# A change to a kernel

A Trainium2 kernel in raw Bass. Each change is traced through the code before it is run; then its result is given, and at the end why.

## The inputs

From the reference program:

~~~python
D_MODEL = 1024
BATCH = 1
SEQ = 256
DEPTH = 2
N_MEM = 256
EPS = 1e-6
NEG_INF = -1e30
Q_BLOCK = 128
DIFF_HEADS = 8
DIFF_QK_DIM = 64
DIFF_V_DIM = 2 * DIFF_QK_DIM
DIFF_QK_WIDTH = 2 * DIFF_HEADS * DIFF_QK_DIM
DIFF_WIDTH = DIFF_HEADS * DIFF_V_DIM
DIL_GROUPS = ((128, 1), (512, 4), (2048, 16))
N_DIL_GROUPS = len(DIL_GROUPS)
DIL_HEADS = 4
DIL_HEAD_DIM = 128
DIL_WIDTH = DIL_HEADS * DIL_HEAD_DIM
DIL_QKV_WIDTH = N_DIL_GROUPS * DIL_WIDTH
MEM_HEADS = 4
MEM_HEAD_DIM = 128
MEM_WIDTH = MEM_HEADS * MEM_HEAD_DIM
N_BRANCH = 3
REL_BUCKETS = 32
REL_MAX_DIST = 1024
N_BIAS_HEADS = DIFF_HEADS + N_DIL_GROUPS * DIL_HEADS
IN_SIZES = (DIFF_QK_WIDTH, DIFF_QK_WIDTH, DIFF_WIDTH, DIFF_WIDTH,
            DIL_QKV_WIDTH, DIL_QKV_WIDTH, DIL_QKV_WIDTH, DIL_WIDTH,
            MEM_WIDTH, MEM_WIDTH, N_BRANCH * D_MODEL)
N_IN = sum(IN_SIZES)
DEPTH_2 = 4
N_MIXERS = 3
HEAD_DIM = 64
RMS_EPS = 1e-6
SWA_Q_HEADS = D_MODEL // HEAD_DIM
SWA_KV_HEADS = SWA_Q_HEADS // 4
def setup_inputs(seed=0):
    out = dict(first_inputs(seed))
    for name, value in second_inputs(seed + 1).items():
        if name != "x":
            out[name + "_2"] = value
    return out
def setup_inputs(seed=0):
    import zlib
    import numpy as np
    out = dict(_drawn_inputs(seed))
    spreads = {}
    factors = {'g_norm': 3.313,
     'g_mem': 8.0,
     'swa_sinks_2': 8.0,
     'gla_b_gate_2': 5.036,
     'gla_head_norm_2': 5.271}
    for name, (base, spread) in spreads.items():
        noise = np.random.default_rng([zlib.crc32(name.encode()), seed]).standard_normal(out[name].shape)
        drawn = base * np.exp(spread * noise) if base else spread * noise
        out[name] = __import__('jax').numpy.asarray(drawn.astype(out[name].dtype))
    for name, factor in factors.items():
        out[name] = (out[name] * factor).astype(out[name].dtype)
    return out
~~~

## The kernel

This version passes the check below. Parts that the changes do not touch are left out, as marked.

~~~python
import math
from contextlib import ExitStack
import numpy as np
import concourse.bass as bass
from concourse import mybir
F32 = mybir.dt.float32
F32R = mybir.dt.float32r
ALU = mybir.AluOpType
ACT = mybir.ActivationFunctionType
AXX = mybir.AxisListType.X
P = 128
D = 1024
# ... lines 13 to 27 left out
def constants():
# ... lines 29 to 50 left out
    mk = np.zeros((P, 8, P), np.float32)
# ... lines 52 to 69 left out
class Q:
    def __init__(self, key):
        self.key, self.n, self.ops, self.seen = key, 0, [], {}
    def wait(self, *toks):
        for t in toks:
            if t is None:
                continue
            if isinstance(t, list):
                self.wait(*t)
                continue
            k, v = t
            if self.seen.get(k, 0) < v:
                self.seen[k] = v
                self.ops.append(("wait", k, v))
    def do(self, fn, *waits, inc=True):
        self.wait(*waits)
# ... lines 86 to 90 left out
    def dma(self, out, in_, key, count, *waits):
        self.wait(*waits)
        self.ops.append(("dma", out, in_, key))
        return (key, count)
    def mm(self, out, lhsT, rhs, start, stop, *waits, inc=False, skip=False):
        return self.do(lambda e: e.matmul(out, lhsT, rhs, start=start, stop=stop, skip_group_check=skip),
                       *waits, inc=inc)
    def tr(self, out, in_, ident, *waits, inc=False):
        return self.do(lambda e: e.transpose(out, in_, ident), *waits, inc=inc)
    def act(self, out, in_, func, *waits, bias=0.0, scale=1.0, accum=None):
        return self.do(lambda e: e.activation(out, in_, func, bias=bias, scale=scale, accum_out=accum), *waits)
    def copy(self, out, in_, *waits):
        return self.do(lambda e: e.tensor_copy(out, in_), *waits)
    def tt(self, out, a, b, op, *waits):
        return self.do(lambda e: e.tensor_tensor(out, a, b, op), *waits)
    def ts(self, out, a, s1, s2, op0, op1, *waits):
        if s2 is None:
            return self.do(lambda e: e.tensor_scalar(out, a, s1, None, op0), *waits)
        return self.do(lambda e: e.tensor_scalar(out, a, s1, s2, op0, op1), *waits)
    def stt(self, out, a, s, b, op0, op1, *waits):
        return self.do(lambda e: e.scalar_tensor_tensor(out=out, in0=a, scalar=s, in1=b, op0=op0, op1=op1), *waits)
    def red(self, out, in_, op, *waits, negate=False):
        return self.do(lambda e: e.tensor_reduce(out, in_, AXX, op, negate=negate), *waits)
    def recip(self, out, in_, *waits):
        return self.do(lambda e: e.reciprocal(out, in_), *waits)
    def memset(self, ap, v, *waits):
        return self.do(lambda e: e.memset(ap, v), *waits)
NRAW = 6
NSPL = 5
LOOK = 3
def program(nc, I, C, out):
    pe, sc, ve, po, sp = Q("pe"), Q("sc"), Q("ve"), Q("po"), Q("sp")
    with ExitStack() as ctx:
        def sb(name, shape, dt=F32):
            return ctx.enter_context(nc.sbuf_tensor(name, shape, dt))
        sems = {k: ctx.enter_context(nc.semaphore("s_" + k)) for k in ("pe", "sc", "ve", "po")}
# ... lines 127 to 130 left out
        whi = sb("whi", [P, NSPL, 2, 512], F32R)
        wlo = sb("wlo", [P, NSPL, 2, 512], F32R)
        X = sb("X", [P, 2, D])
        class TA:
# ... lines 135 to 139 left out
            def write(self, b0, nb, toks):
                for b in range(b0, b0 + nb):
                    self.tok[b] = toks
            def waits(self, b0, nb):
                return [t for b in range(b0, b0 + nb) for t in self.free[b]]
        HT, OT = TA("HT"), TA("OT")
# ... lines 146 to 151 left out
        mod = sb("mod", [P, 192])
# ... lines 153 to 161 left out
        GB = [ctx.enter_context(nc.psum_tensor(f"G{i}", [P, 512], F32)) for i in range(4)]
        AB = [ctx.enter_context(nc.psum_tensor(f"A{i}", [P, 2, 512], F32)) for i in range(2)]
# ... lines 164 to 174 left out
        gfree = [[] for _ in range(4)]
# ... lines 176 to 182 left out
        class Blk:
# ... lines 184 to 194 left out
            def release(self, toks):
                for j in range(self.k, self.k + self.n):
                    pbusy[j] = False
                    pfree[j] = list(toks)
# ... lines 199 to 207 left out
        pend, live, place = [], [None] * 2, list(slots)
        def halve():
            assert not busy()
            place[:] = [Half(s, k) for s in slots for k in range(2)]
            live[:] = [None] * 4
        def whole():
            assert not busy()
            for s in slots:
                hs = [h for h in place if h.j // 2 == s.j]
                s.ps_free, s.S_free, s.W_free = ([t for h in hs for t in free_of(h)[i]] for i in range(3))
            place[:] = slots
# ... lines 219 to 235 stand in the diff
            while True:
                fits = any(not any(pbusy[k:k + n]) for k in range(NB - n + 1))
                if fits and (pbusy.count(False) >= n + 4 or not busy()):
                    return Blk(n)
                if not busy():
                    raise MemoryError(f"{n} of " + "".join("#" if b else "." for b in pbusy))
                step()
        def drain(cond):
            while not cond():
                if not busy():
                    raise MemoryError("".join("#" if b else "." for b in pbusy))
                step()
        def cseg(w, r0, nk, segs):
            res, at = [], 0
            for c0, n in segs:
                res.append((at, n, w[r0:r0 + nk * P, c0:c0 + n].rearrange("(c p) n -> p c n", p=P)))
# ... lines 252 to 331 left out
        stream = list(full_plan())
# ... lines 333 to 336 left out
        spl_free = [[] for _ in range(NSPL)]
        state = {"piece": 0, "half": 0}
        halves = []
        adaq = []
        acc_blk = {}
        def fetch():
            i = state["piece"]
            state["piece"] += 1
            kind, key, segs = stream[i]
            r = i % NRAW
            rw = raw[:, r, :, :]
            for at, n, src in segs:
                if at == "dn":
                    dst = rw.rearrange("p (c a) n -> p c (a n)", a=2)
                else:
                    dst = rw[:, :, at:at + n]
# ... lines 353 to 365 left out
            else:
# ... lines 367 to 371 left out
                for c in range(4):
# ... lines 373 to 375 left out
                    else:
                        t = ve.stt(b.a, rw[:, c, :], cc, b.a, ALU.mult, ALU.add, ld, t or b.tok)
                    b.tok = [t]
                raw_free[r] = [t]
                if k == 1:
                    adaq.append((l, u, b))
        def ada_sums():
            while adaq:
                l, u, b = adaq.pop(0)
                g = gbank()
                for n in range(4):
                    t = pe.mm(GB[g][:, n:n + 1], b.a[:, n * P:n * P + P], ones[:, :], True, True,
                              gfree[g], b.tok, tconst, inc=(n == 3))
                b.release([t])
                m = l * 48 + u * 4
                tv = ve.tt(mod[:, m:m + 4], GB[g][:, 0:4], adb[:, m:m + 4], ALU.add, t, tadb)
                gfree[g] = [tv]
                mod_tok[l] = tv
        mod_tok = {}
        def take(key):
            while len(halves) < LOOK + 1 and state["piece"] < len(stream):
                fetch()
            k, s, t = halves.pop(0)
            assert k == key, (k, key)
            return s, t
        def gemm(A, b0, key, K, modes, evac):
            gs = [gbank(), gbank()]
            nk = K // P
            for kk in range(0, nk, 2):
                s, wt = take(key)
                pe.wait(wt, [t for b in range(b0 + kk, b0 + kk + 2) for t in A.tok[b]])
                if kk == 0:
                    pe.wait(gfree[gs[0]])
                    if modes != "TT":
                        pe.wait(gfree[gs[1]])
                todo = []
                for i in range(2):
                    kc, kb = kk + i, b0 + kk + i
                    fst, lst = kc == 0, kc == nk - 1
                    if modes == "TT":
                        for t in range(2):
                            o = GB[gs[t]][:, :]
# ... lines 418 to 421 left out
                    else:
                        for hf in range(2):
                            for q in range(2):
                                o = GB[gs[hf]][:, q * 256:q * 256 + 256]
                                if modes[hf] == "F":
                                    c = hf * 256 + q * P
                                    a = (whi[:, s, i, c:c + P], wlo[:, s, i, c:c + P])
                                    w = (A.hi[:, kb, :], A.lo[:, kb, :])
                                else:
                                    a = (A.hi[:, kb, q * P:q * P + P], A.lo[:, kb, q * P:q * P + P])
                                    w = (whi[:, s, i, hf * 256:hf * 256 + 256],
                                         wlo[:, s, i, hf * 256:hf * 256 + 256])
                                f = fst and q == 0
                                todo += [(hf, o, a[0], w[0], f, False), (hf, o, a[0], w[1], False, False),
                                         (hf, o, a[1], w[0], False, lst)]
                if modes == "TT":
                    todo.sort(key=lambda z: z[0])
                second = False
                for n, (bk, o, a, w, f, e) in enumerate(todo):
# ... lines 441 to 453 stand in the diff
            return t
        def load(eng, name, dst, src, *waits):
            sem(name)
            return eng.dma(dst, src, name, 16, *waits)
        memb = mk_blk(8)
        tmem = load(sp, "mem0", memb.a.rearrange("p (t d) -> p t d", t=2),
                    I["mem"][0].rearrange("(t p) d -> p t d", p=P), memb.w)
        tx = load(sp, "x", X[:, :, :], I["x"][0].rearrange("(t p) d -> p t d", p=P))
        vrows = mk_blk(1)
        vr = vrows.a[:, 0:P]
        tid = load(sp, "id", ident[:, :], C["ident"])
# ... lines 465 to 467 left out
        def vload(dst, src, *w):
            nonlocal_n[0] += 16
            return sp.dma(dst, src, "vr", nonlocal_n[0], *w)
# ... lines 471 to 478 left out
        COL = dict(g_norm=0, g_mem=16, gain=32, c=96, head=104, g_final=106, f_norm=114)
# ... lines 480 to 491 left out
        t1 = ve.memset(ones[:, :], 1.0)
        t2 = ve.memset(mhalf[:, :], -0.5)
# ... lines 494 to 497 left out
        gfree[g] = [tcols]
# ... lines 499 to 504 left out
        gfree[g] = [tadb]
# ... lines 506 to 525 left out
        t2 = ve.tt(btb.a[0:20, :], GB[g][0:20, :], dmk, ALU.add, t, tdm)
        gfree[g] = [t2]
# ... lines 528 to 534 left out
        for i in range(6):
            sem(f"bias{i}")
# ... lines 537 to 544 left out
        def rstd_of(ss, n, mult, *w):
# ... lines 546 to 548 left out
            t = po.tt(r, ms, mhalf[:, 0:n], ALU.pow, t, tconst)
            return r, t
        def squares(src, stok):
            jb = mk_blk(8)
            ss = smc(4)
            ts_ = [sc.act(jb.a[:, n * 512:n * 512 + 512], src[:, n // 2, (n % 2) * 512:(n % 2) * 512 + 512],
                          ACT.Square, stok, jb.w, accum=ss[:, n:n + 1]) for n in range(4)]
            jb.release(ts_)
            return ss, ts_
        def rstd2(ss, *w):
            s2 = smc(2)
            sv = ss.rearrange("p (t u) -> p t u", u=2)
            t = ve.tt(s2, sv[:, :, 0], sv[:, :, 1], ALU.add, *w)
            return rstd_of(s2, 2, 1.0 / D, t)
        def diag_rstd(ss, stok):
            r, tr_ = rstd2(ss, stok)
            db = mk_blk(1)
            db.tok = [ve.ts(db.a[:, t * P:t * P + P], ident[:, :], r[:, t:t + 1], None, ALU.mult, None, tr_, tid, db.w)
# ... lines 567 to 573 stand in the diff
                    for t in range(2):
                        kc = 2 * b + i
                        o = GB[g][:, i * 256 + t * P:i * 256 + t * P + P]
                        if diag is None:
                            tk = pe.tr(o, src[:, t, kc * P:kc * P + P], ident[:, :], stok, gfree[g], tid,
                                       inc=(i == 1 and t == 1))
# ... lines 580 to 610 stand in the diff
            return [t1, t2]
        def exps(S, ap_list, nm, sums, *w):
            for n, a in enumerate(ap_list):
                t = sc.act(a, a, ACT.Exp, *w, bias=nm[:, n:n + 1], accum=sums[:, n:n + 1])
            return t
        def diff_head(l, h, qb, kb, vb, hs):
            def task(sl):
                j = h % 4
                q = qb.a.rearrange("p (m b c) -> p m b c", m=2, b=2)
                k = kb.a.rearrange("p (m b c) -> p m b c", m=2, b=2)
                p0 = 64 * (j % 2)
                vv = vb.a.rearrange("p (t e) -> p t e", t=2)[:, :, j * P:j * P + P]
                r, tb = get_bias(sl, 0, h)
                yield
                for t in range(2):
                    for m in range(2):
                        tk = pe.mm(sl.ps[:, t, m * 256:m * 256 + 256], q[p0:p0 + 64, m, j // 2, t * P:t * P + P],
                                   k[p0:p0 + 64, m, j // 2, :], True, True, qb.tok, kb.tok, sl.ps_free,
                                   inc=(t == 1 and m == 1))
                yield
                S = sl.S[:, 0:1024].rearrange("p (t m k) -> p t m k", t=2, m=2)
                for t in range(2):
                    bt = bias_t[:, r, 128 - 128 * t:384 - 128 * t].unsqueeze(1).to_broadcast([P, 2, 256])
                    tv = ve.stt(S[:, t], sl.ps[:, t, :].rearrange("p (m k) -> p m k", m=2), 0.125, bt,
# ... lines 635 to 688 left out
        def dil_head(l, hh, blk, st):
            def task(sl):
# ... lines 691 to 693 left out
                for t in range(2):
# ... lines 695 to 699 left out
                    S = sl.S[:, 0:768].rearrange("p (g k) -> p g k", g=3)
                    psf = sl.ps[:, :, :].rearrange("p a b -> p (a b)")
                    for gi in range(3):
                        r, tb = bs[gi]
                        tv = ve.stt(S[:, gi, :], psf[:, gi * 256:gi * 256 + 256], 128 ** -0.5,
# ... lines 705 to 715 left out
                    for n in range(6):
                        tk = pe.tr(psf[:, n * P:n * P + P], sl.S[:, n * P:n * P + P], ident[:, :], t1, tv,
                                   inc=(n == 5))
# ... lines 719 to 733 left out
                OT.write(b, 1, split_ps(OT.hi[:, b, :], OT.lo[:, b, :], tmp.a, OT.waits(b, 1), t1))
# ... lines 735 to 740 left out
        def mem_head(l, h, B, st):
            def task(sl):
# ... lines 743 to 750 left out
                S = sl.S[:, 0:512].rearrange("p (t k) -> p t k", t=2)
# ... lines 752 to 754 left out
                for t in range(2):
                    te = sc.act(S[:, t, :], p2[:, t, :], ACT.Exp, tn, sl.S_free, bias=nm2[:, t:t + 1],
                                scale=128 ** -0.5, accum=su[:, t:t + 1])
# ... lines 758 to 779 left out
                OT.write(h, 1, split_ps(OT.hi[:, h, :], OT.lo[:, h, :], tmp.a, OT.waits(h, 1), t1))
# ... lines 781 to 786 left out
        def ev_copy(blk, view):
            def f(g, ps, t):
                tc = sc.act(view(g), ps[:, :], ACT.Copy, t, blk.w)
                blk.tok = blk.tok + [tc]
                return [tc]
            return f
        def quad(b, g):
            return b.a[:, g * 512:g * 512 + 512]
# ... lines 795 to 803 left out
        def layer1(l):
# ... lines 805 to 812 left out
            gm = cols[:, COL["g_mem"] + 8 * l:COL["g_mem"] + 8 * l + 8]
# ... lines 814 to 827 left out
            st = {"n": 0}
# ... lines 829 to 863 left out
            def gate_of(i, u):
                gb = mk_blk(4)
# ... lines 866 to 871 left out
            def y_of(key, A, b0, K, u, gb, first):
                last = []
                def ev(g, ps, t):
                    m = mg[:, g, u * 512:u * 512 + 512]
                    if first:
                        tv = ve.stt(m, quad(gb, g), 1.0, ps[:, :], ALU.add, ALU.mult, t, gb.tok, merged.w)
                        mtok[(g, u)] = tv
                    else:
                        tv = ve.stt(quad(gb, g), quad(gb, g), 1.0, ps[:, :], ALU.add, ALU.mult, t, gb.tok)
# ... lines 881 to 886 left out
            for u in range(2):
                gb = gate_of(2, u)
                drain(lambda: sts[0]["n"] == 4)
                y_of(("ym", l, u), OT, 0, 512, u, gb, True)
            V = []
            for hf in range(2):
                qb, kb, vb, gb = mk_blk(4), mk_blk(4), mk_blk(4), mk_blk(4)
# ... lines 894 to 897 left out
                gemm(HT, 0, ("diff", l, hf, 3), D, "TT",
                     lambda g, ps, t, gb=gb: silu2(quad(gb, g), ps[:, :], t, gb))
# ... lines 900 to 902 left out
            drain(lambda: all(s["n"] == 2 for s in sts[1:]))
            for u in range(2):
                gb = gate_of(1, u)
                y_of(("yb", l, u), OT, 4, 512, u, gb, False)
            gbs = [gate_of(0, u) for u in range(2)]
            drain(lambda: not busy())
            for hf in range(2):
                vb, gb, hs = V[hf]
# ... lines 911 to 920 left out
            for u in range(2):
                def ev(g, ps, t):
                    tmp = mk_blk(2)
                    xs = X[:, g, u * 512:u * 512 + 512]
                    tv = ve.tt(xs, ps[:, :], xs, ALU.add, t, xtok)
# ... lines 926 to 932 left out
        class Sub:
# ... lines 934 to 936 left out
            def write(self, b, n, t):
                self.A.write(self.b0 + b, n, t)
            def waits(self, b, n):
                return self.A.waits(self.b0 + b, n)
        def bcast(c0, src, stok):
            b = mk_blk(4)
            for hf in range(2):
                g = gbank()
                for n in range(4):
                    c = c0 + hf * 4 + n
                    t = pe.mm(GB[g][:, n * P:n * P + P], src[:, c:c + 1].to_broadcast([P, P]), ident[:, :], True, True,
                              stok, gfree[g], inc=(n == 3))
                tv = sc.act(b.a[:, hf * 512:hf * 512 + 512], GB[g][:, :], ACT.Copy, t, b.w)
                gfree[g] = [tv]
                b.tok = b.tok + [tv]
            return b
        def final_norm(c0, dst):
            gb = bcast(c0, cols, tcols)
# ... lines 955 to 977 left out
        def softmax_pv2(sl, t, S3, wd, tv, tn, nm, pv, ob, hp):
            nk = t + 1
            K = nk * P
# ... lines 981 to 988 left out
            for kc in range(nk):
                for n in range(2):
                    tk = pe.tr(sl.ps[:, (kc * 2 + n) * P:(kc * 2 + n) * P + P], S3[:, n, kc * P:kc * P + P],
                               ident[:, :], t2, inc=(kc == nk - 1 and n == 1))
            sl.S_free = [tk]
            yield
            tw = sc.act(sl.W[:, 0:2 * K], sl.ps[:, 0:2 * K], ACT.Copy, tk, sl.W_free)
            yield
            W = sl.W.rearrange("p (k n q) -> p k n q", k=2, n=2)
            r0 = 64 * hp
            tk = pv(sl.ps[r0:r0 + 64, 0:256].rearrange("p (n q) -> p n q", n=2), W, nk, tw)
            sl.W_free = [tk]
            yield
            tt_ = split_ps(OT.hi[r0:r0 + 64, ob:ob + 2, t * P:t * P + P], OT.lo[r0:r0 + 64, ob:ob + 2, t * P:t * P + P],
                           sl.ps[r0:r0 + 64, 0:256].rearrange("p (n q) -> p n q", n=2), OT.waits(ob, 2), tk)
            for b in (ob, ob + 1):
                OT.tok[b] = OT.tok[b] + tt_
# ... lines 1006 to 1012 stand in the diff
            snk = cb.a[:, 512:528]
            trp = load(po, f"rp{l}", cb.a[:, 0:256], C["rope"], cb.w)
            tms = load(po, f"ms{l}", msk, C["swamask"], cb.w)
            tsk = load(po, f"sk{l}", snk, I["swa_sinks_2"][j].unsqueeze(0).to_broadcast([P, 16]), cb.w)
            modulated(l, 0)
            def rope_bank(ps, t, dst, nh, tb, blk):
                tmp = Blk(2)
                x = ps[:, 0:nh * 64].rearrange("p (h a b) -> p h a b", a=2, b=32)
                d = dst[:, 0:nh * 64].rearrange("p (h a b) -> p h a b", a=2, b=32)
# ... lines 1022 to 1024 left out
                t1 = ve.tt(d, x, c, ALU.mult, tb, trp, blk.w)
                t2 = ve.tt(m, x[:, :, ::-1, :], s, ALU.mult, tb, trp, tmp.w)
                t3 = po.tt(dst[:, 0:nh * 64], dst[:, 0:nh * 64], tmp.a[:, 0:nh * 64], ALU.add, t1, t2)
                tmp.release([t3])
                return t2, t3
            kvb = mk_blk(4)
            def ev_kv(g, ps, t):
                t2, t3 = rope_bank(ps, g, kvb.a[:, g * 512:g * 512 + 256], 4, t, kvb)
                t4 = sc.act(kvb.a[:, g * 512 + 256:g * 512 + 512], ps[:, 256:512], ACT.Copy, t, t2, kvb.w)
# ... lines 1034 to 1039 stand in the diff
                g = gbank()
                for n in (2 * n2, 2 * n2 + 1):
                    for t in range(2):
                        for dup in range(2):
                            c = (n % 2) * 256 + t * P
                            tk = pe.mm(GB[g][64 * dup:64 * dup + 64, c:c + P],
                                       kvb.a[:, t * 512 + n * 64:t * 512 + n * 64 + 64], ident[:, :], True, True,
                                       kvb.tok, gfree[g], inc=(n % 2 == 1 and t == 1 and dup == 1), skip=True)
                tc = sc.act(kT.a[:, n2 * 512:n2 * 512 + 512], GB[g][:, :], ACT.Copy, tk, kT.w)
                gfree[g] = [tc]
                kT.tok = kT.tok + [tc]
            st = {"n": 0, "t": []}
            qTs = []
            halve()
            for b in range(8):
                OT.tok[b] = []
            def heads(kv, hp, t, qT):
                def task(sl):
                    q = qT.a.rearrange("p (n c) -> p n c", n=4)
                    K = (t + 1) * P
# ... lines 1060 to 1066 left out
                    mk = msk[:, 256 - K:256].unsqueeze(1).to_broadcast([P, 2, K])
# ... lines 1068 to 1072 left out
                    def pv(o, W, nk, tw):
                        for kc in range(nk):
                            v = kvb.a[:, kc * 512 + 256 + kv * 64:kc * 512 + 256 + kv * 64 + 64]
                            tk = pe.mm(o, v, W[:, kc], kc == 0, kc == nk - 1, tw, kvb.tok, inc=(kc == nk - 1),
                                       skip=True)
# ... lines 1078 to 1082 left out
            for u in range(2):
# ... lines 1084 to 1089 left out
                qT = mk_blk(4)
# ... lines 1091 to 1106 left out
            drain(lambda: not busy())
# ... lines 1108 to 1111 left out
        def logsig(z, n, ztok, tmp):
# ... lines 1113 to 1115 left out
            return ve.stt(z, z, 0.0, tmp, ALU.min, ALU.subtract, t)
        def narrow(w, name):
            wb = mk_blk(1)
            src = wb.a[:, 0:P].rearrange("p (c n) -> p c n", n=16)
            tl = load(po, name, src, w.rearrange("(c p) n -> p c n", p=P), wb.w)
            t1 = sc.act(w16h[:, :, :], src, ACT.Copy, tl, w16_free)
            t2 = ve.tt(w16l[:, :, :], src, w16h[:, :, :].bitcast(F32), ALU.subtract, t1, w16_free)
            wb.release([t2])
            g = gbank()
            for t in range(2):
                for kc in range(8):
                    a = (HT.hi[:, kc, t * P:t * P + P], HT.lo[:, kc, t * P:t * P + P])
                    o = GB[g][:, t * 16:t * 16 + 16]
                    pe.wait(t1, t2, HT.tok[kc], gfree[g])
                    pe.mm(o, a[0], w16h[:, kc, :], kc == 0, False, skip=True)
                    pe.mm(o, a[0], w16l[:, kc, :], False, False, skip=True)
                    tk = pe.mm(o, a[1], w16h[:, kc, :], False, kc == 7, skip=True, inc=(kc == 7))
            w16_free[:] = [tk]
# ... lines 1134 to 1141 stand in the diff
            gfree[g] = [tc]
            g = gbank()
            for t in range(2):
                tk = pe.tr(GB[g][0:16, t * P:t * P + P], ab_.a[:, t * 16:t * 16 + 16], ident[:, :], tc, gfree[g],
                           inc=(t == 1))
            aT = mk_blk(1)
            ta = ve.copy(aT.a[0:16, :], GB[g][0:16, 0:256], tk, aT.w)
            gfree[g] = [ta]
            ab_.release([tk])
            wg, bgt = mk_blk(2), mk_blk(2)
            tw = load(po, "wgu", wg.a[0:16, :], I["gla_w_gate_up_2"][0], wg.w)
            tb = load(po, "bgt", bgt.a, I["gla_b_gate_2"].to_broadcast([P, 512]), bgt.w)
            la = mk_blk(4)
            tl = []
            tmp = mk_blk(2)
            for t in range(2):
                g = gbank()
                tk = pe.mm(GB[g][:, :], aT.a[0:16, t * P:t * P + P], wg.a[0:16, :], True, True, ta, tw, gfree[g],
                           inc=True)
                z = la.a[:, t * 512:t * 512 + 512]
                t1 = ve.tt(z, GB[g][:, :], bgt.a, ALU.add, tk, tb, la.w, tmp.w)
                gfree[g] = [t1]
                tl.append(logsig(z, 512, t1, tmp.a))
                tmp.w = [tl[-1]]
# ... lines 1166 to 1178 stand in the diff
                def task(sl):
                    q = qT.a[:, h * 256:h * 256 + 256]
                    k = kT.a[:, h * 256:h * 256 + 256]
                    psf = sl.ps[:, :, :].rearrange("p a b -> p (a b)")
                    ps8 = psf.rearrange("p (n c) -> p n c", n=8)
                    S8 = sl.S[:, 0:1024].rearrange("p (n c) -> p n c", n=8)
                    E = sl.S[:, 0:1024]
                    W = sl.W
                    kc0 = W[:, 1280:1536]
                    for t in range(2):
                        yield
                        for hf in range(2):
                            if hf == 0:
                                tk = pe.mm(sl.ps[:, 0, :], la.a[:, t * 512 + h * P:t * 512 + h * P + P],
                                           dec.a[:, 0:512], True, True, la.tok, td, sl.ps_free)
                            else:
                                pe.mm(sl.ps[:, 1, 0:384], la.a[:, t * 512 + h * P:t * 512 + h * P + P],
# ... lines 1196 to 1212 left out
                        for n in range(8):
                            lh, rh = (KE[:, n, :], S8[:, n, :]) if n < 7 else (kt, qt)
                            tk = pe.mm(ps8[:, n, :], lh, rh, True, True, t1, t2, tw01 if t == 1 else None,
                                       inc=(n == 7))
# ... lines 1217 to 1223 left out
                    wt = [t1, tr_, tw01]
                    yield
                    vb = V[h // 2]
# ... lines 1227 to 1253 left out
                    st["t"].append(t4)
                return task
            for h in range(2):
                pend.append(head(h))
            gemm(HT, 0, ("gla", l, 2), D, "TT", ev_copy(V[0], lambda g: quad(V[0], g)))
            gemm(HT, 0, ("gla", l, 3), D, "TT", ev_copy(V[1], lambda g: quad(V[1], g)))
            gemm(HT, 0, ("gla", l, 4), D, "TT", lambda g, ps, t: silu2(quad(R[0], g), ps[:, :], t, R[0]))
            gemm(HT, 0, ("gla", l, 5), D, "TT", lambda g, ps, t: silu2(quad(R[1], g), ps[:, :], t, R[1]))
            for h in range(2, 4):
                pend.append(head(h))
            drain(lambda: not busy())
            for b in V + [qT, kT, la, dec, mk]:
                b.release(st["t"])
            hn = cols[:, COL["head"]:COL["head"] + 2]
            for i in range(2):
                rel = to_T(R[i].a.rearrange("p (t e) -> p t e", t=2), st["t"], Sub(OT, 4 * i), scol=hn, ctok=tcols,
                           nk=4, hn=True)
# ... lines 1271 to 1278 stand in the diff
            cb = mk_blk(3)
            cum, msk = cb.a[:, 0:512], cb.a[:, 512:768]
            tcm = load(po, "cum", cum, C["cum"], cb.w)
            tmk = load(po, "fm", msk, C["foxmask"], cb.w)
            tbf = load(po, "bf", bf[:, 0:16], I["fox_b_f_2"].to_broadcast([P, 16]), fb.w)
            for t in range(2):
                t1 = ve.tt(z[:, t * 16:t * 16 + 16], GB[g][:, t * 16:t * 16 + 16], bf[:, 0:16], ALU.add, tk, tbf, fb.w)
            gfree[g] = [t1]
            tz = logsig(z, 32, t1, tp)
            lq = fb.a[:, 96:128]
            g = gbank()
            for t in range(2):
                for jj in range(t + 1):
                    tk = pe.mm(GB[g][:, t * 16:t * 16 + 16], cum[:, jj * 256 + t * P:jj * 256 + t * P + P],
                               z[:, jj * 16:jj * 16 + 16], jj == 0, jj == t, tz, tcm, gfree[g],
                               inc=(t == 1 and jj == t))
            tlq = ve.copy(lq, GB[g][:, 0:32], tk)
# ... lines 1296 to 1303 stand in the diff
                def task(sl):
                    K = (t + 1) * P
                    p0 = 64 * hp
                    for n in range(2):
                        h = h0 + 2 * n + hp
                        bl = (h // 2) % 4
                        o = sl.ps[:, n * 256:n * 256 + K]
                        pe.mm(o, qb.a[p0:p0 + 64, bl * 256 + t * P:bl * 256 + t * P + P],
                              kb.a[p0:p0 + 64, bl * 256:bl * 256 + K], True, False, qb.tok, kb.tok, tz8, tcm,
                              sl.ps_free, skip=True)
                        for jj in range(t + 1):
                            k0 = jj * P
                            tk = pe.mm(sl.ps[:, n * 256 + k0:n * 256 + K],
                                       z8[:, jj * 16 + h:jj * 16 + h + 1].to_broadcast([P, P]),
                                       cum[:, jj * 256 + k0:jj * 256 + K], False, jj == t, inc=(n == 1 and jj == t),
                                       skip=True)
# ... lines 1320 to 1325 left out
                    t2 = ve.tt(S3[:, :, 0:K], S3[:, :, 0:K], msk[:, 256 - K:256].unsqueeze(1).to_broadcast([P, 2, K]),
                               ALU.add, t1, tmk)
                    nm = smc(2)
                    tn = ve.red(nm, S3[:, :, 0:K], ALU.max, t2, negate=True)
                    def pv(o, W, nk, tw):
                        for n in range(2):
                            h = (h0 + 2 * n + hp) % 8
                            for kc in range(nk):
                                tk = pe.mm(o[:, n], vb.a[:, kc * 512 + h * 64:kc * 512 + h * 64 + 64], W[:, kc, n, :],
                                           kc == 0, kc == nk - 1, tw, vb.tok, inc=(n == 1 and kc == nk - 1),
                                           skip=True)
                        return tk
                    yield from softmax_pv2(sl, t, S3, K, t2, tn, nm, pv, h0 // 2, hp)
                    st["n"] += 1
                    st["t"] += [sl.ps_free[0]]
# ... lines 1341 to 1349 stand in the diff
                    for t in range(2):
                        for hp in range(2):
                            pend.append(heads(h0, hp, t, qb, kb, vb))
            drain(lambda: not busy())
            whole()
            for b in rel_list + [fb, cb]:
# ... lines 1356 to 1362 stand in the diff
                b0 = 2 * (v % 4)
                for kc in range(2):
                    s, wt = take(("dn", l, v))
                    pe.wait(wt, OT.tok[b0 + kc])
                    if v == 0 and kc == 0:
                        pe.wait(dacc_wait[0])
                    for t in range(2):
                        a = (OT.hi[:, b0 + kc, t * P:t * P + P], OT.lo[:, b0 + kc, t * P:t * P + P])
                        for n in range(2):
# ... lines 1372 to 1378 stand in the diff
                return tk
            for v in range(12):
                if v < 11:
                    b0 = 2 * (v % 4)
                    tmp = mk_blk(4)
                    t1_, t2_ = tmp.a[:, 0:512], tmp.a[:, 512:1024]
                    keep = {}
                    def ev(g, ps, t):
                        if g == 0:
                            ta = sc.act(t1_, ps[:, :], ACT.Tanh, t, tmp.w, scale=0.5)
                            keep["t"] = ve.stt(t1_, t1_, 1.0, ps[:, :], ALU.add, ALU.mult, ta)
                            return [keep["t"]]
                        tb = ve.stt(t2_, t1_, 0.5, ps[:, :], ALU.mult, ALU.mult, t, keep["t"], tmp.w)
                        hi = OT.hi[:, b0:b0 + 2, :].rearrange("p a c -> p (a c)")
                        lo = OT.lo[:, b0:b0 + 2, :].rearrange("p a c -> p (a c)")
                        th = sc.act(hi, t2_, ACT.Copy, tb, OT.waits(b0, 2))
                        tl = po.tt(lo, t2_, hi.bitcast(F32), ALU.subtract, tb, th, OT.waits(b0, 2))
                        OT.write(b0, 2, [th, tl])
                        keep["r"] = [th, tl]
# ... lines 1398 to 1409 stand in the diff
            gb.release(nx)
        xsq[:] = squares(X, [tx])
        for l in range(2):
            layer1(l)
        xtok[:] = final_norm(COL["g_final"], X)
        xsq[:] = squares(X, xtok)
        ada_sums()
        for l in range(4):
            gb = (swa_layer, gla_layer, fox_layer)[l % 3](l)
            nx, sq, n4 = [], [], smc(4)
            for u in range(2):
                gemm(OT, 0, ("wo2", l, u), D, "TT", residual(gb, u, nx, sq, n4))
            gb.release(nx)
# ... lines 1423 to 1425 left out
        assert state["piece"] == len(stream) and not halves, (state, len(halves))
        tf = final_norm(COL["f_norm"], X)
        tout = load(sp, "out", out[0].rearrange("(t p) d -> p t d", p=P), X[:, :, :], tf)
        sp.wait(tout, scr[0])
        block = ctx.enter_context(nc.Block())
        def run(q):
            def f(eng):
                own = sems.get(q.key)
                for op in q.ops:
                    if op[0] == "wait":
# ... lines 1436 to 1469 left out
~~~

## The check

Each version is built for the chip and then run in the instruction-level simulator with its race detector on. The run must end, and the outputs must be finite and agree with the reference within bounds. A version can fail by a data race, a semaphore race, a deadlock, NaN or inf, wrong values, a read of memory that it has not written, or a refusal by the build. The simulator fills memory that was never written with NaN and refuses most reads of bytes that still belong to an earlier tile. The race detector takes semaphore waits and drains, with what follows from them, as order. Queue order serves between TensorE's matmuls and transposes, except in the row-tile case below; on another engine it does not order a compute instruction's write after an earlier compute instruction's read, whatever the distance. It also counts as data races, when nothing orders them, two engines on one PSUM bank and 32-partition quadrant, reads included; two matmuls from different row tiles of one tiling mode into one bank and quadrant; and two Pool instructions in which different Q7 cores both read or both write the same 16 partitions, the cores being counted from each operand's start partition. A wait on an engine's compute instruction covers its earlier compute instructions. Most reads of SBUF or PSUM bytes last written under another tensor's name are refused, padding included.

## Change 1, to the kernel above

~~~diff
--- before.py
+++ after.py
@@ -219,17 +219,18 @@
             live[:] = [None] * 2
         def free_of(h):
             return h.ps_free, h.S_free, h.W_free
+        age = [0]
         def step():
             for j in range(len(place)):
                 if live[j] is None and pend:
-                    live[j] = pend.pop(0)(place[j])
+                    age[0] += 1
+                    live[j] = (age[0], pend.pop(0)(place[j]))
                     break
-            for j in range(len(place)):
-                if live[j] is not None:
-                    try:
-                        next(live[j])
-                    except StopIteration:
-                        live[j] = None
+            for a, j in sorted(((live[j][0], j) for j in range(len(place)) if live[j]), reverse=True):
+                try:
+                    next(live[j][1])
+                except StopIteration:
+                    live[j] = None
         def busy():
             return bool(pend) or any(x is not None for x in live)
         def mk_blk(n):
@@ -441,13 +442,16 @@
                     if bk == 1 and not second and kk == 0:
                         pe.wait(gfree[gs[1]])
                         second = True
-                    t = pe.mm(o, a, w, f, e, inc=(n == len(todo) - 1), skip=True)
+                    end0 = modes == "TT" and kk == nk - 2 and n == len(todo) // 2 - 1
+                    t = pe.mm(o, a, w, f, e, inc=(n == len(todo) - 1 or end0), skip=True)
+                    if end0:
+                        gfree[gs[0]] = evac(0, GB[gs[0]], t)
                 spl_free[s] = [t]
                 if kk % 4 == 2:
                     if kk == nk - 2:
                         for b in range(b0, b0 + nk):
                             A.free[b] = [t]
-                        for g in range(2):
+                        for g in range(modes == "TT", 2):
                             gfree[gs[g]] = evac(g, GB[gs[g]], t)
                     ada_sums()
                 step()
@@ -567,7 +571,7 @@
                       for t in range(2)]
             return db
         def to_T(src, stok, dst, scol=None, bcol=None, const=1.0, ctok=None, nk=8, hn=False, diag=None):
-            done = []
+            ready = []
             for b in range(nk // 2):
                 g = gbank()
                 for i in range(2):
@@ -580,31 +584,41 @@
                         else:
                             tk = pe.mm(o, src[:, t, kc * P:kc * P + P], diag.a[:, t * P:t * P + P], True, True, stok,
                                        gfree[g], diag.tok, inc=(i == 1 and t == 1))
-                hi = dst.hi[:, 2 * b:2 * b + 2, :].rearrange("p a c -> p (a c)")
-                lo = dst.lo[:, 2 * b:2 * b + 2, :].rearrange("p a c -> p (a c)")
-                fr = dst.waits(2 * b, 2)
-                if scol is None:
-                    t1 = sc.act(hi, GB[g][:, :], ACT.Copy, tk, fr, scale=const)
-                    t2 = ve.stt(lo, GB[g][:, :], const, hi.bitcast(F32), ALU.mult, ALU.subtract, t1, fr)
-                    gfree[g] = [t2]
-                else:
+                tmp = None
+                if scol is not None:
                     tmp = mk_blk(2)
                     for i in range(2):
                         kc = (2 * b + i) % 2 if hn else 2 * b + i
                         s1 = scol[:, kc:kc + 1]
                         ps = GB[g][:, i * 256:i * 256 + 256]
                         o = tmp.a[:, i * 256:i * 256 + 256]
-                        if bcol is None:
+                        if b % 2:
+                            s2 = 0.0 if bcol is None else bcol[:, kc:kc + 1]
+                            tv = sc.act(o, ps, ACT.Identity, tk, ctok, tmp.w, bias=s2, scale=s1)
+                        elif bcol is None:
                             tv = ve.ts(o, ps, s1, None, ALU.mult, None, tk, ctok, tmp.w)
                         else:
                             tv = ve.ts(o, ps, s1, bcol[:, kc:kc + 1], ALU.mult, ALU.add, tk, ctok, tmp.w)
                     gfree[g] = [tv]
-                    t1 = sc.act(hi, tmp.a, ACT.Copy, tv, fr)
-                    t2 = ve.tt(lo, tmp.a, hi.bitcast(F32), ALU.subtract, t1, tv, fr)
-                    tmp.release([t2])
-                dst.write(2 * b, 2, [t1, t2])
-                done = [tk]
-            return done
+                    tk2 = tv
+                ready.append((b, g, tmp, tk if tmp is None else tk2))
+                if len(ready) == 2:
+                    to_T_split(dst, const, *ready.pop(0))
+            to_T_split(dst, const, *ready.pop(0))
+            return [tk]
+        def to_T_split(dst, const, b, g, tmp, tv):
+            hi = dst.hi[:, 2 * b:2 * b + 2, :].rearrange("p a c -> p (a c)")
+            lo = dst.lo[:, 2 * b:2 * b + 2, :].rearrange("p a c -> p (a c)")
+            fr = dst.waits(2 * b, 2)
+            if tmp is None:
+                t1 = sc.act(hi, GB[g][:, :], ACT.Copy, tv, fr, scale=const)
+                t2 = ve.stt(lo, GB[g][:, :], const, hi.bitcast(F32), ALU.mult, ALU.subtract, t1, fr)
+                gfree[g] = [t2]
+            else:
+                t1 = sc.act(hi, tmp.a, ACT.Copy, tv, fr)
+                t2 = ve.tt(lo, tmp.a, hi.bitcast(F32), ALU.subtract, t1, tv, fr)
+                tmp.release([t2])
+            dst.write(2 * b, 2, [t1, t2])
         def split_ps(dst_hi, dst_lo, src, fr, *w):
             t1 = sc.act(dst_hi, src, ACT.Copy, fr, *w)
             t2 = ve.tt(dst_lo, src, dst_hi.bitcast(F32), ALU.subtract, fr, t1, *w)
@@ -1006,7 +1020,6 @@
             sl.ps_free = [tt_[-1]]
         def swa_layer(l):
             j = l // 3
-            gb = bcast(l * 48 + 16, mod, mod_tok[l])
             cb = mk_blk(3)
             rp = cb.a[:, 0:256].rearrange("p (s t d) -> p s t d", s=2, t=2)
             msk = cb.a[:, 256:512]
@@ -1034,6 +1047,7 @@
                 kvb.tok = kvb.tok + [t3, t4]
                 return [t4]
             gemm(HT, 0, ("swa", l, 2), D, "TT", ev_kv)
+            gb = bcast(l * 48 + 16, mod, mod_tok[l])
             kT = mk_blk(4)
             kt = kT.a.rearrange("p (n c) -> p n c", n=4)
             for n2 in range(2):
@@ -1134,8 +1148,13 @@
             return g, tk
         w16_free = []
         def gla_layer(l):
-            gb = bcast(l * 48 + 16, mod, mod_tok[l])
             modulated(l, 0)
+            dec, mk = mk_blk(5), mk_blk(4)
+            td = load(po, "gd", dec.a[:, 0:1152], C["gladec"], dec.w)
+            tmk = load(po, "gm", mk.a, C["glamask"], mk.w)
+            qT, kT = mk_blk(4), mk_blk(4)
+            gemm(HT, 0, ("gla", l, 0), D, "FF", ev_copy(qT, lambda g: quad(qT, g)))
+            gemm(HT, 0, ("gla", l, 1), D, "FF", ev_copy(kT, lambda g: quad(kT, g)))
             g, tk = narrow(I["gla_w_in_2"][0][:, 3072:3088], "w16a")
             ab_ = mk_blk(1)
             tc = ve.copy(ab_.a[:, 0:32], GB[g][:, 0:32], tk, ab_.w)
@@ -1166,13 +1185,7 @@
             for b in (aT, wg, bgt, tmp):
                 b.release([tl[-1], tk])
             la.tok = tl
-            drain(lambda: not busy())
-            dec, mk = mk_blk(5), mk_blk(4)
-            td = load(po, "gd", dec.a[:, 0:1152], C["gladec"], dec.w)
-            tmk = load(po, "gm", mk.a, C["glamask"], mk.w)
-            qT, kT = mk_blk(4), mk_blk(4)
-            gemm(HT, 0, ("gla", l, 0), D, "FF", ev_copy(qT, lambda g: quad(qT, g)))
-            gemm(HT, 0, ("gla", l, 1), D, "FF", ev_copy(kT, lambda g: quad(kT, g)))
+            gb = bcast(l * 48 + 16, mod, mod_tok[l])
             st = {"n": 0, "t": []}
             V, R = [mk_blk(4), mk_blk(4)], [mk_blk(4), mk_blk(4)]
             def head(h):
@@ -1271,8 +1284,12 @@
                 R[i].release(rel)
             return gb
         def fox_layer(l):
-            gb = bcast(l * 48 + 16, mod, mod_tok[l])
             modulated(l, 0)
+            st = {"n": 0, "t": []}
+            rel_list = []
+            qb, kb = mk_blk(4), mk_blk(4)
+            gemm(HT, 0, ("fox", l, 0), D, "FF", ev_copy(qb, lambda g: quad(qb, g)))
+            gemm(HT, 0, ("fox", l, 2), D, "FF", ev_copy(kb, lambda g: quad(kb, g)))
             g, tk = narrow(I["fox_w_in_2"][0][:, 3072:3088], "w16b")
             fb = mk_blk(1)
             z, bf, tp = fb.a[:, 0:32], fb.a[:, 32:64], fb.a[:, 64:96]
@@ -1296,8 +1313,7 @@
             gfree[g] = [tlq]
             z8 = fb.a[:, 128:160]
             tz8 = ve.ts(z8, z, -8.0, None, ALU.mult, None, tz)
-            st = {"n": 0, "t": []}
-            rel_list = []
+            gb = bcast(l * 48 + 16, mod, mod_tok[l])
             for b in range(8):
                 OT.tok[b] = []
             def heads(h0, hp, t, qb, kb, vb):
@@ -1341,9 +1357,11 @@
                 return task
             halve()
             for u in range(2):
-                qb, kb, vb = mk_blk(4), mk_blk(4), mk_blk(4)
-                gemm(HT, 0, ("fox", l, u), D, "FF", ev_copy(qb, lambda g: quad(qb, g)))
-                gemm(HT, 0, ("fox", l, 2 + u), D, "FF", ev_copy(kb, lambda g: quad(kb, g)))
+                if u:
+                    qb, kb = mk_blk(4), mk_blk(4)
+                    gemm(HT, 0, ("fox", l, u), D, "FF", ev_copy(qb, lambda g: quad(qb, g)))
+                    gemm(HT, 0, ("fox", l, 2 + u), D, "FF", ev_copy(kb, lambda g: quad(kb, g)))
+                vb = mk_blk(4)
                 gemm(HT, 0, ("fox", l, 4 + u), D, "TT", ev_copy(vb, lambda g: quad(vb, g)))
                 rel_list += [qb, kb, vb]
                 for h0 in (8 * u, 8 * u + 4):
@@ -1356,7 +1374,6 @@
                 b.release(st["t"])
             return gb
         def ffn(l):
-            gb = bcast(l * 48 + 40, mod, mod_tok[l])
             modulated(l, 1)
             dacc_wait = [slots[0].ps_free + slots[1].ps_free]
             def down(v):
@@ -1372,7 +1389,7 @@
                             o = AB[t][:, n, :]
                             pe.mm(o, a[0], whi[:, s, n, :], v == 0 and kc == 0, False, skip=True)
                             pe.mm(o, a[0], wlo[:, s, n, :], False, False, skip=True)
-                            tk = pe.mm(o, a[1], whi[:, s, n, :], False, v == 10 and kc == 1, skip=True,
+                            tk = pe.mm(o, a[1], whi[:, s, n, :], False, False, skip=True,
                                        inc=(t == 1 and n == 1))
                     spl_free[s] = [tk]
                     OT.free[b0 + kc] = [tk]
@@ -1398,12 +1415,27 @@
                         return [tb]
                     gemm(HT, 0, ("gu", l, v), D, "FF", ev)
                     tmp.release(keep["r"])
-                if v > 0:
-                    tk = down(v - 1)
+                if v == 1:
+                    gb = bcast(l * 48 + 40, mod, mod_tok[l])
+                if 0 < v < 11:
+                    down(v - 1)
             nx, fr, sq, n4 = [], [[], []], [], smc(4)
+            ws = [take(("dn", l, 10)) for _ in range(2)]
             for t in range(2):
                 for n in range(2):
+                    for kc in range(2):
+                        s, wt = ws[kc]
+                        b = 4 + kc
+                        pe.wait(wt, OT.tok[b])
+                        o = AB[t][:, n, :]
+                        a = (OT.hi[:, b, t * P:t * P + P], OT.lo[:, b, t * P:t * P + P])
+                        pe.mm(o, a[0], whi[:, s, n, :], False, False, skip=True)
+                        pe.mm(o, a[0], wlo[:, s, n, :], False, False, skip=True)
+                        tk = pe.mm(o, a[1], whi[:, s, n, :], False, kc == 1, skip=True, inc=(kc == 1))
                     fr[t] += residual(gb, n, nx, sq, n4)(t, AB[t][:, n, :], tk)
+            for kc in range(2):
+                spl_free[ws[kc][0]] = [tk]
+                OT.free[4 + kc] = [tk]
                 slots[t].ps_free = fr[t]
             xtok[:] = nx + sq
             xsq[:] = [n4, sq]
~~~

### Trace

1. Hunks in order, no judgement yet.
 - `step()`: `live` holds `(age, generator)`; tasks are stepped newest first.
 - `gemm`: for "TT", bank `gs[0]` is evacuated after the first half of the last `todo`.
 - `to_T`: the hi/lo split moves to `to_T_split`, one pair late; odd `b` scales on ScalarE into `tmp`. Touches GB banks, `gfree`, `tmp`, HT/OT.
 - `swa_layer`, `gla_layer`, `fox_layer`: `bcast` moves later. In gla, `dec`, `mk`, `qT`, `kT` and two gemms move ahead of `narrow` and one `drain` goes. In fox, the first q/k gemms move forward.
 - `ffn`: `bcast` moves to `v == 1`. `down(10)` becomes a tail that takes both "dn" halves at once into `ws`, then runs bank by bank over AB. `spl_free`, `OT.free` and `slots[t].ps_free` are set afterwards.

2. `step()`. Does any reader still expect a bare generator? `busy()` tests `x is not None`, and `halve`/`whole` store lists of `None`. The sorted list is built from truthy tuples before stepping, and each `j` occurs once. Emission order of independent tasks changes, but their waits are tokens in the code. Closed.

3. `gemm`, K=1024. nk=8, so kk is 0,2,4,6. The last trip has 24 entries: 2 sub-chunks, 2 banks, and the term count of `modes == "TT"` in left-out lines; whatever it is, the sort by bank puts equal halves apart, and `n == len(todo)//2 - 1` is the last entry of bank 0. (The count 24 is not established by printed lines; only the symmetry over `for t in range(2)` is needed.) That matmul has `inc=True`, so `t` is a completion token. `evac(0)` reads bank `gs[0]` while PE goes on in `gs[1]`, another bank, which the Trainium skill's PSUM page says runs clean. `range(modes == "TT", 2)` is `range(1,2)`, so bank 0 is not evacuated twice.

4. Could `evac(0)` run a task with a stale `A.free`, since it is set later? `residual` calls `mk_blk`, which may call `step()`. The `step()` at the end of trips kk=0,2,4 already ran tasks before `A.free` was set, so tasks active then cannot depend on it for the blocks being read; during `wo2` everything printed ends in `drain(lambda: not busy())`. No new access shown.

5. `to_T`. Trip b=0 appends, b=1 appends and splits b=0, b=2 splits b=1, b=3 splits b=2, and the tail splits b=3. For nk=4 there are two trips: one split inside and one at the tail. Without `scol`, two banks are held; `gfree` of the older is set before the third `gbank()`. With four banks a rotation leaves room (the body of `gbank` is left out).

6. The odd branch: `sc.act(o, ps, ACT.Identity, ..., bias=s2, scale=s1)`. Both scale and bias may be [P,1] pointers, and ScalarE may read PSUM. `gfree[g] = [tv]` names the second ACTIVATE, whose wait covers the first. The copy to `hi` waits `tv`, and the subtraction waits `t1` and `tv`, so `tmp` is written before it is read. `tmp.release([t2])` is last, and `t2` follows `t1`. Closed.

7. Layers. Stream order: gla takes 0,1, then 2..5; fox takes 0,2,4,1,3,5 as before. `narrow` and `bcast` take nothing. At gla's start, swa has drained, so the removed `drain` guarded no live task. `gb` is used only by `residual`, after its new place. `qb, kb` for u=0 exist before the `if u:` loop reads them. Closed.

8. `ffn` main loop. For v=1..10 `down(v-1)` runs 0..9; v=0 and 11 run none. Accumulation starts at `v == 0 and kc == 0`. The tail handles 10 with b0 = 2*(10%4) = 4, matching `b = 4 + kc`; the stop is at kc==1 for each bank. `gb` is set at v=1 before the tail. Values agree.

9. `ws = [take(("dn", l, 10)) for _ in range(2)]`. Does holding two splits fit in `NSPL = 5`? `take` does `while len(halves) < LOOK + 1 ... fetch()`, so below 4. How many halves does one fetch add? The weight-split loop is left out, but sizes show it: a raw piece has four 512-wide chunks (`for c in range(4)` over `rw[:, c, :]`; "dn" views it as `(c a)` with a=2), while a slot of `whi` holds `2, 512`. A piece therefore fills two slots, and one "dn" key is taken twice. Ada pieces add none.

10. Running the counts. Start: 0, fetch to 4, pop to 3. Second take: 3 < 4, fetch to 5, pop to 4. Third: 4, no fetch, pop to 3. Fourth: fetch to 5, pop to 4. Every group takes an even number (4 for K=1024, 2 for K=512, 2 for `down`), so each pair starts at 4 while the stream lasts.

11. The tail with that state. Let the first "dn" half be number h, in slot h%5. First take: 4 queued, pop h; queued h+1, h+2, h+3. Second take: 3 < 4, so `fetch()` emits the splits of h+4 and h+5. Slot (h+5)%5 equals h%5. Six halves are alive in five slots.

12. Does a wait protect slot h%5? The protection is `spl_free[s] = [tk]`. In `down` and `gemm` it is set after the matmuls of each half and before the next `take`. In the tail it is set after all matmuls, in `for kc in range(2): spl_free[ws[kc][0]] = [tk]`. When h+5 is split, `spl_free` still holds the matmul of half h-5. The split's writes thus wait at most for that, for its raw DMA and its own partner engine, none of which follows the tail.

13. Could the tail's matmuls be ordered the other way? They do `pe.wait(wt, OT.tok[b])`, where `wt` is the token of h or h+1, older than the split of h+5. So PE reads `whi[:, s, n, :]` and `wlo` of slot h%5 with nothing between it and the new writes, on different engines. The write may also come first and give wrong weights, but the unordered pair exists on any schedule. It needs the stream not to be exhausted: after `ffn` of an early layer (`for l in range(4)`) there are still the next layer's pieces, so it fetches.

14. Remaining: `slots[t].ps_free = fr[t]` now stands inside `for kc`, with t left at 1, so `slots[0].ps_free` is not renewed. The next layer's matmuls into AB[0] need HT, made from X, which the residual writes after reading AB[0]; `xtok` and `xsq` carry that. This one is likely ordered anyway.

15. Weighing. The certain fault is the overwritten split slot in the `ffn` tail, met in the first layer's `ffn`. Its shape is a write on the splitting engines against a PE read in SBUF with no wait. The race detector should report that before outputs are compared; wrong values would be the second face of the same fault. The only unseen part is the split loop of `fetch`, whose two halves per piece follow from the sizes. The forecast is a data race.

Verdict before the run: it fails with a data race (chance of passing: 7 in 100).

### Result

The version failed with a data race.

~~~text
RaceCondition: Single-core race (core 0)
WRITE(whi) without proper synchronization with prior op READ(whi) which is PE instruction #7187, but this WRITE is only synchronized with PE instructions through #7172.
Prior Instruction I-8029 :  PE Matmult out=[dt.float32@A1_set:[[1024, 128], [1, 512]]] in=[dt.float32r@whi_set+1024:[[5120, 128], [1, 512]], dt.float32r@OTl_set+1152:[[2048, 128], [1, 128]]] start_tensor_calc=False stop_tensor_calc=False tile_size=(128, 128) tile_position=(0, 0) 
Current Instruction I-16511 : ACT Activation out=[dt.float32r@whi_set+1024:[[5120, 128], [1, 1024]]] in=[dt.float32@raw_set+5120:[[12288, 128], [1, 1024]], 0, 1, 0] func=ActivationFunctionType.Copy  update:S[s_sc]++1
~~~

## Trying a fix

Steps 9 to 13 found it. `whi_set+1024` is slot 1; PE #7187 reads it with `OTl_set+1152`, block 4, t=1. The ACT split, waiting only through #7172, belongs to the second `take`. A repair can delay that fetch past `spl_free`; step 14's `slots[t]` is mended too.

~~~diff
--- before.py
+++ after.py
@@ -1421,5 +1421,5 @@
                     down(v - 1)
             nx, fr, sq, n4 = [], [[], []], [], smc(4)
-            ws = [take(("dn", l, 10)) for _ in range(2)]
+            ws = [take(("dn", l, 10)), halves.pop(0)[1:]]
             for t in range(2):
                 for n in range(2):
@@ -1437,5 +1437,7 @@
                 spl_free[ws[kc][0]] = [tk]
                 OT.free[4 + kc] = [tk]
-                slots[t].ps_free = fr[t]
+                slots[kc].ps_free = fr[kc]
+            while len(halves) < LOOK + 1 and state["piece"] < len(stream):
+                fetch()
             xtok[:] = nx + sq
             xsq[:] = [n4, sq]
~~~

The first take leaves three halves, so the direct pop needs no fetch. The refill then goes from two halves to four, and both reused slots name PE matmuls already emitted: the last of `down(9)` and the last of the tail. No slot is added, so space is unchanged. The fetch now follows the residuals, which may shift block placement slightly. A second fault in the moved gla or fox code, hidden until now, is the larger risk. Chance of passing: 80 in 100.

The patched version passed the check.

The run bears out that the fetch before the tail was the fault; not run on a chip. The patch cures it: slot h%5 is rewritten only behind its last tail matmul. It gives up splitting the next piece ahead of the tail. Raising `NSPL` to 6 would also separate the slots, if SBUF has room, so delaying the fetch is not the only repair. The `slots[kc].ps_free` hunk was not tested alone, nor was the explicit refill, which the next `take` would do anyway.

## Why change 1 failed

The deciding rule, from the code and the message: a split slot may be rewritten only after a wait that covers its last reader. Before the change, `down` set `spl_free[s]` after each half's matmuls and before the next `take`, so a fetch always found the reader's token there. A chip could read wrong weights, since the Trainium skill's overview page calls unsynchronised concurrent access to one memory a real hazard.

The trace in hindsight. The trace's forecast was right, and steps 9 to 13 decided it.

Step 12 is false in "wait at most for that", meaning half h-5. The ACT write is ordered through the PE work just before the tail. That is likely `down(9)`'s last matmul, half h-1, whose slot the split of h+4 reuses. The conclusion survives.

Step 3's "24 entries" rests on left-out lines, as it says, and is likely 12: 2 sub-chunks, 2 banks and, if "TT" uses the three split terms of the other branch, three matmuls each. The halves are equal either way. That a split waits on `spl_free` is also left out; the message fits it.

Step 14's slip, `slots[0].ps_free` not renewed, is mended in the patched version, but the failing run did not report it, so no run shows that it was a fault. Steps 3 to 7, on early evacuation, the late split and the moved layers, concern code that the patched version keeps and that passed.

To carry over. When a change holds several prefetched slots at once, count the slots held, those already filled and still queued, and those the prefetch fills before the first one's release token is recorded, and compare the sum with the ring size.
